# Transformer block with attention branches, convolution and product-key expert layer

A Trainium2 kernel in raw Bass, and a series of changes to it. Each change is traced through the code, then its result is given.

`build_schedule` writes the list STEPS, and the tensor, scalar and vector engines walk it in the same order. The sync engine streams weights through a ring of NW = 5 slots; tensor projects and scores, scalar evacuates and exponentiates, and vector reduces row maxima and combines branches. Score tiles rotate over the scb banks by `n % 3`, and heads 12 to 27 share four slots of Q2 and K2. The expert layer then runs 128 tiles: the first 64 are stored in `kept` while gate matrices are built from one-hot matmuls through `stage`, and the last 64 are paired with the kept ones to form the outputs. Counting semaphores order the handovers between engines and DMAs.

## The inputs

The reference program's inputs, by name, type and shape:

~~~text
x: float32 [1, 512, 1024]
mem: float32 [1, 256, 1024]
positions: int32 [1, 512]
norm_g: float32 [1, 1024]
w_in: float32 [1, 1024, 7328]
b_gate: float32 [1, 3072]
q_norm_g: float32 [1, 384]
w_uq: float32 [1, 384, 768]
kv_norm_g: float32 [1, 256]
w_ukv: float32 [1, 256, 1024]
q_head_g: float32 [1, 96]
k_head_g: float32 [1, 96]
conv_w: float32 [1, 3, 512]
conv_b: float32 [1, 512]
mem_norm_g: float32 [1, 1024]
w_mkv: float32 [1, 1024, 1024]
mem_q_g: float32 [1, 128]
mem_k_g: float32 [1, 128]
w_br_attn: float32 [1, 512, 1024]
w_br_conv: float32 [1, 512, 1024]
w_br_mem: float32 [1, 512, 1024]
w_out: float32 [1, 1024, 1024]
norm1_g_2: float32 [1, 1024]
w_in_2: float32 [1, 1024, 3080]
b_forget_2: float32 [1, 8]
w_out_2: float32 [1, 1024, 1024]
norm2_g_2: float32 [1, 1024]
peer_wq_2: float32 [1, 1024, 2048]
peer_subkeys_2: float32 [1, 8, 2, 128, 128]
peer_u_2: float32 [1, 16384, 1024]
peer_v_2: float32 [1, 16384, 1024]
normf_g_2: float32 [1024]
~~~

## The kernel

This version passes the check below. Parts that the changes do not touch are left out, as marked.

~~~python
from contextlib import ExitStack
import numpy as np
import concourse.bass as bass
from concourse import mybir
F32 = mybir.dt.float32
F32R = mybir.dt.float32r
BF16 = mybir.dt.bfloat16
U32 = mybir.dt.uint32
I32 = mybir.dt.int32
ALU = mybir.AluOpType
ACT = mybir.ActivationFunctionType
AX = mybir.AxisListType
P = 128
D = 1024
KD = D // P
T = 512
TB = T // P
MEM = 256
MB = MEM // P
HEADS = 8
QL, KVL = 3, 2
NOPE, ROPE = 64, 32
QKD = NOPE + ROPE
HALF = ROPE // 2
DH = 64
MEM_HEADS = 4
EPS = 1e-6
ATT2 = 16
TOPK = 16
NT = 128
NS = 64
NG = NT - NS
PEER_HEADS = 8
NKEYS = 128
NEG = -1e30
BIG = 3.0e38
COLS = {}
_n = 0
for _name, _k in (("norm", 8), ("qn", 3), ("kvn", 2), ("qh", 1), ("kh", 1), ("cw", 12), ("cb", 4), ("memn", 8),
                  ("mq", 1), ("mk", 1), ("bg", 24), ("norm1", 8), ("norm2", 8), ("bf", 1), ("invf", 1), ("eps", 1)):
    COLS[_name] = _n
    _n += _k
NCOLS = _n
CN = {}
_n = 0
for _name, _k in (("ident", 128), ("negid", 128), ("ones", 128), ("rot", 128), ("iota", 128), ("iota16", 16),
                  ("msf", 128), ("mtf", 128), ("msd", 512), ("mtd", 512), ("cnt", 512)):
    CN[_name] = _n
    _n += _k
NCONST = _n
NKEEP = CN["msf"]
LOADS = []
PROJ = []
STEPS = []
TEMPS = {}
POST_OF = []
def build_schedule():
    if STEPS:
        return
    def load(kind, i, n):
        LOADS.append((kind, i, n))
        return len(LOADS) - 1
    def proj(kind, i, loads, temp=False):
        n = len(PROJ)
        PROJ.append((kind, i, loads))
        if temp:
            TEMPS[n] = len(TEMPS)
            POST_OF.append(None)
        STEPS.append(("proj", n))
        return n
    posts = [0]
    def post(kind, i, ns):
        posts[0] += 1
        for n in ns:
            POST_OF[TEMPS[n]] = posts[0]
        STEPS.append(("post", kind, i, ns, posts[0]))
    def tile(kind, i, k, m, temp=False):
        return proj(kind, i, [load(kind, i, k * m)], temp)
    def pre_q(h):
        tile("uq", h, QL, QKD)
    def pre_k(h):
        tile("uk", h, KVL, NOPE)
    conv_ns = []
    def conv_part(c):
        conv_ns.append(tile("conv", c, KD, P, True))
        if c % 4 == 3:
            post("conv", c // 4, conv_ns[-4:])
# ... lines 88 to 98 left out
    L = load("uv", 0, KVL * 512)
# ... lines 100 to 102 left out
    def filler(k=1):
        for _ in range(k):
            if fill:
                conv_part(fill.pop(0))
    def prep_mla(h):
        yield lambda: pre_q(h)
        yield lambda: (pre_k(h), STEPS.append(("norm", f"q{h}")))
        yield lambda: STEPS.append(("norm", f"k{h}"))
        yield lambda: STEPS.append(("rope", h, 0))
        yield lambda: STEPS.append(("rope", h, 1))
# ... lines 113 to 119 left out
    for h in range(HEADS):
        nxt = prep_mla(h + 1) if h + 1 < HEADS else iter(())
        def more():
            f = next(nxt, None)
            if f:
                f()
# ... lines 126 to 148 left out
    for h in range(MEM_HEADS):
        tile("qm", h, KD, P)
    for h in range(MEM_HEADS):
        tile("mk", h, KD, P)
        STEPS.append(("norm", f"mq{h}"))
    Ls = [load("mv", c, 1024) for c in range(4)]
    for tb in range(MB):
        proj("mv", tb, Ls)
    for h in range(MEM_HEADS):
        STEPS.append(("norm", f"mk{h}"))
    def gate(i):
        n = tile("gate", i, KD, P, i < 4)
        if i < 4:
            post("gate", i, [n])
    for h in range(MEM_HEADS):
        a = HEADS + h
        for qb in range(TB):
            STEPS.append(("S", a, qb))
        gate(2 * h)
        STEPS.append(("M", a))
# ... lines 169 to 176 left out
    for f in range(KD):
        for b in range(3):
            L1 = load("rb", 3 * f + b, 12 * P)
            n1 = proj("r", 3 * f + b, [L1], True)
            n2 = proj("br", 3 * f + b, [L1], True)
            post("rb", 3 * f + b, [n1, n2])
    for f in range(KD):
        post("res", f, [tile("wo", f, KD, P, True)])
    STEPS.append(("norm", "x2"))
    post("forget", 0, [tile("wf", 0, KD, 8, True)])
    for g in range(2):
        if g == 0:
            Ls = [load("v2", c, 1024) for c in range(4)]
            for tb in range(TB):
                proj("v2", tb, Ls)
    def qk2(p, s):
        tile("qk2", 2 * p + s, KD, P)
    qk2(0, 0)
    qk2(0, 1)
    for qb in range(TB):
        STEPS.append(("S", 12, qb))
    qk2(1, 0)
    STEPS.append(("M", 12))
    for j in range(ATT2):
        a = 12 + j
        STEPS.append(("T", a, 0))
        STEPS.append(("T", a, 1))
        STEPS.append(("PV", a, 0))
        STEPS.append(("T", a, 2))
        STEPS.append(("PV", a, 1))
        STEPS.append(("T", a, 3))
        STEPS.append(("PV", a, 2))
        STEPS.append(("PV", a, 3))
        STEPS.append(("O", a))
        if j + 1 < ATT2:
            if j % 2 == 0:
                for qb in range(TB):
                    STEPS.append(("S", a + 1, qb))
                if j // 2 + 1 < 8:
                    qk2(j // 2 + 1, 1)
                STEPS.append(("M", a + 1))
            else:
                for qb in range(TB):
                    STEPS.append(("S", a + 1, qb))
                if j == 5:
                    Ls = [load("v2", 4 + c, 1024) for c in range(4)]
                    for tb in range(TB):
                        proj("v2", TB + tb, Ls)
                if j // 2 + 2 < 8:
                    qk2(j // 2 + 2, 0)
                STEPS.append(("M", a + 1))
    for f in range(KD):
        post("res2", f, [tile("wo2", f, KD, P, True)])
    STEPS.append(("norm", "h2"))
    STEPS.append(("high_h",))
    for i in range(2 * PEER_HEADS):
        tile("wq", i, KD, P)
        if i:
            STEPS.append(("keys", i - 1))
    STEPS.append(("keys", 2 * PEER_HEADS - 1))
def norm_shape(key):
    if key in ("x", "x2", "h2"):
        return KD, D, T
    if key == "mem":
        return KD, D, MEM
    if key == "ql":
        return QL, QL * P, T
    if key == "kvl":
        return KVL, KVL * P, T
# ... lines 246 to 250 left out
def program(nc, t_in, out):
    build_schedule()
    ctx = ExitStack()
    with ctx:
        def sem(name):
            return ctx.enter_context(nc.semaphore(name))
        SB = 52480
        LOW = 2 * KD * T + NKEEP + NCOLS + NCOLS % 2 + 960 + 3 * T
        def place(name, off, shape, dt):
            with nc.sbuf_tensor(name + "_before", [P, off], F32) if off else ExitStack():
                with nc.sbuf_tensor(name, [P] + shape, dt) as buffer:
                    return buffer
        low = place("low", 0, [LOW], F32)
        blocks = place("blocks", LOW, [SB - LOW], F32)
        TAIL = LOW + 16384 + 4096
        staged = place("staged", LOW, [16384], F32)
        v_raw = place("v_raw", LOW + 12288, [4, D], F32)
        tail = place("tail", TAIL, [SB - TAIL], F32)
        def region(off, n, k=None, of=None):
            at, base = of or ((low, 0) if off < LOW else (blocks, LOW))
            v = at[:, off - base:off - base + n]
            return v if k is None else v.rearrange("p (k n) -> p k n", k=k)
        xT = region(0, 4096, KD)
        hT = region(4096, 4096, KD)
# ... lines 275 to 289 left out
        NW = 5
        ring = region(o, NW * 1536, NW)
        o += NW * 1536
        NE = 6
# ... lines 294 to 301 left out
        PT = region(o, 4 * T, 4)
        o += 4 * T
        VA = region(o, 4096).rearrange("p (t h d) -> p t h d", t=TB, h=HEADS)
# ... lines 305 to 342 left out
        VB = region(R1 + 8192, 4096).rearrange("p (t h d) -> p t h d", t=TB, h=HEADS)
        assert R1 + 12288 <= o - (T + 2) - 3 * T - 8 - T
        def rt(off, n, k=None):
            return region(TAIL + off, n, k, (tail, TAIL))
        UR = rt(0, 4 * 1024, 4)
        AF = rt(8192, 4 * T, 4)
        pq = AF
        GR = rt(10240, 4 * T, 4)
# ... lines 351 to 370 left out
        VR = v_raw
# ... lines 372 to 384 left out
        def col(name, i=0, p0=0, p1=P):
            return cols[p0:p1, COLS[name] + i:COLS[name] + i + 1]
        bank = [ctx.enter_context(nc.psum_tensor(f"bank{i}", [P, T], F32)) for i in range(8)]
# ... lines 388 to 391 left out
        kept = nc.dram_tensor("kept_hidden", (NS, P, T), F32, kind="Internal").ap()
        gates = nc.dram_tensor("gates", (NKEYS, P, T), F32, kind="Internal").ap()
# ... lines 394 to 464 left out
        NORMS = [s[1] for s in STEPS if s[0] == "norm"]
# ... lines 466 to 472 left out
        for s in STEPS:
# ... lines 474 to 479 left out
            elif s[0] == "M":
                auxi[("M", s[1])] = n
                n += 1
            elif s[0] == "PV" and HEADS <= s[1] < 12 and s[2] == 0:
                auxi[("den", s[1])] = n
                n += 1
        tiles = [s for s in STEPS if s[0] in ("S", "T")]
        tile_no = {s: i for i, s in enumerate(tiles)}
        s_no = {s: i + 1 for i, s in enumerate(x for x in tiles if x[0] == "S")}
        t_no = {s: i + 1 for i, s in enumerate(x for x in tiles if x[0] == "T")}
        pv_no = {s[1:]: i + 1 for i, s in enumerate(x for x in STEPS if x[0] == "PV")}
        cnt_no = {s[1:]: i + 1 for i, s in enumerate(x for x in STEPS if x[0] == "T" and x[1] >= 20)}
        rope_no = {s[1:]: i + 1 for i, s in enumerate(x for x in STEPS if x[0] == "rope")}
        M_no = {s[1]: i + 1 for i, s in enumerate(x for x in STEPS if x[0] == "M")}
        O_no = {s[1]: i + 1 for i, s in enumerate(x for x in STEPS if x[0] == "O")}
        post_no = {s[1:3]: s[4] for s in STEPS if s[0] == "post"}
        last_use = {}
        for n, (_, _, loads) in enumerate(PROJ):
            for L in loads:
                last_use[L] = n
        def n_keys(a):
            return MB if HEADS <= a < 12 else TB
        def q0(a, kb):
            return kb * P if a >= 12 else 0
        def at_least(eng, sem, value):
            if not isinstance(value, int) or value > 0:
                eng.wait_ge(sem, value)
        def rounds(eng, n, body, first=False, last=False):
            a, b = int(first), n - int(last)
            if first:
                body(0, False)
            if b > a:
                with eng.Fori(a, b) as it:
                    body(it, False)
            if last:
                body(n - 1, True)
        block = ctx.enter_context(nc.Block())
        @block.sync
        def _(sp):
            sp.dma_start(xT, t_in["xT"]).then_inc(s_x, 16)
            sp.dma_start(cols, t_in["cols"]).then_inc(s_par, 16)
            sp.dma_start(const, t_in["const"][:, 0:NKEEP]).then_inc(s_const, 16)
            def weights(L):
                kind, i, n = LOADS[L]
                if L >= NW:
                    sp.wait_ge(s_proj, last_use[L - NW] + 1)
                sp.dma_start(ring[:, L % NW, 0:n], t_in[kind][i]).then_inc(s_w[L % NW], 16)
            for L in range(len(LOADS)):
                weights(L)
                if L == NW - 1:
                    sp.dma_start(craw, t_in["const"][:, NKEEP:NCONST]).then_inc(s_raw, 16)
                    sp.dma_start(pos_i[NOPE:QKD, :], t_in["pos"].to_broadcast([ROPE, T])).then_inc(s_pos, 16)
                    sp.dma_start(memT, t_in["memT"]).then_inc(s_mem, 16)
                if LOADS[L][:2] == ("wq", 0):
                    sp.wait_ge(s_O, len(O_no))
                    sp.dma_start(sk, t_in["sk"]).then_inc(s_sk, 16)
            def load_u(e, slot):
                at_least(sp, s_ulo, e - 3)
                sp.dma_start(UR[:, slot, :], t_in["uT"][bass.ds(e, 1)].rearrange("s p n -> p (s n)"))\
                    .then_inc(s_u[slot], 16)
            def keep(e, slot):
                sp.wait_ge(s_gelu, e + 1)
                sp.dma_start(kept[bass.ds(e, 1)].rearrange("s p n -> p (s n)"), AF[:, slot, :])\
                    .then_inc(s_kept[slot], 16)
            sp.wait_ge(s_proj, pi[("wo2", KD - 1)] + 1)
            for e in range(4):
                load_u(e, e)
            for tb in range(TB):
                def tiles_of_block(it, _):
                    for u in range(4):
                        keep(it * 4 + (16 * tb + u), u)
                        load_u(it * 4 + (16 * tb + u + 4), u)
                rounds(sp, 4, tiles_of_block)
                for u in range(2):
                    sp.wait_ge(s_ge[u], 16 * (tb + 1))
                for c in range(4):
                    sp.dma_start(gates[32 * c:32 * c + 32, :, tb * P:(tb + 1) * P].rearrange("i j t -> j i t"),
                                 stage[:, 32 * c:32 * c + 32, :]).then_inc(s_gst, 16)
                sp.wait_ge(s_gst, 64 * (tb + 1))
            for u in range(4):
                sp.wait_ge(s_kept[u], 16 * NS // 4)
            v2w = t_in["v"].rearrange("(w g) p n -> g p w n", w=2)
            g2w = gates.rearrange("(w g) p n -> g p w n", w=2)
            def load_group(g, half):
                at_least(sp, s_vlo, g * 2 - 2)
                sp.dma_start(VR[:, 2 * half:2 * half + 2, :], v2w[bass.ds(g, 1)].rearrange("s p w n -> p (s w) n"))\
                    .then_inc(s_v[half], 16)
                at_least(sp, s_act, g * 2 - 2)
                sp.dma_start(GR[:, 2 * half:2 * half + 2, :], g2w[bass.ds(g, 1)].rearrange("s p w n -> p (s w) n"))\
                    .then_inc(s_g[half], 16)
                at_least(sp, s_alo, g * 2 - 2)
                sp.dma_start(AF[:, 2 * half, :], kept[bass.ds(g, 1)].rearrange("s p n -> p (s n)"))\
                    .then_inc(s_h[half], 16)
            for u in range(2):
                sp.wait_ge(s_ge[u], T // 8)
            load_group(0, 0)
            load_group(1, 1)
            sp.dma_start(gf, t_in["gf"].to_broadcast([P, D])).then_inc(s_gf, 16)
            def group_loads(it, last):
                for q in range(4):
                    if not last:
                        load_u(it * 4 + (NS + q + 4), q)
                    if not last or q < 2:
                        load_group(it * 4 + (q + 2), q % 2)
            rounds(sp, NG // 4, group_loads, last=True)
            for tb in range(TB):
                sp.wait_ge(s_fin, tb + 1)
# ... lines 587 to 590 left out
        def _(pool):
# ... lines 592 to 595 left out
            nc.gpsimd.memset(zc[:, 0:T + 2], 0.0).then_inc(s_init, 1)
            pool.wait_ge(s_O, 12)
            nc.gpsimd.memset(Q2[NOPE:QKD, :, :], 0.0).then_inc(s_init2, 1)
            pool.wait_ge(s_init2, 1)
# ... lines 600 to 605 left out
            nc.gpsimd.memset(Q2[NOPE:NOPE + 1, :, :], 1.0).then_inc(s_init2, 1)
            for j in range(ATT2):
                a = 12 + j
                if j == 0:
# ... lines 610 to 614 left out
            pool.wait_ge(s_kb[3], 16 * 4)
            def low_u(e, slot):
                pool.wait_ge(s_uhi, e + 1)
                nc.gpsimd.tensor_tensor(U2[:, slot % 2, 1].rearrange("p k e -> p (k e)"), UR[:, slot, :],
                                        U2[:, slot % 2, 0].rearrange("p k e -> p (k e)").bitcast(F32),
                                        ALU.subtract).then_inc(s_ulo, 1)
            def low_v(e, slot):
                pool.wait_ge(s_vhi, e + 1)
                nc.gpsimd.tensor_tensor(V2[:, slot, 1], VR[:, slot, :], V2[:, slot, 0].bitcast(F32),
                                        ALU.subtract).then_inc(s_vlo, 1)
# ... lines 625 to 627 left out
            def low_parts(it, last):
                for q in range(4):
                    if not last or q < 2:
                        low_u(it * 4 + (NS + q + 2), (q + 2) % 4)
                    for w in range(2):
                        low_v(it * 8 + (2 * q + w), 2 * (q % 2) + w)
            rounds(pool, NG // 4, low_parts, last=True)
        @block.tensor
        def _(pe):
            mm = nc.tensor.matmul
            def need_aux(i):
                if i >= 2:
                    pe.wait_ge(s_auxfree[i % 2], i // 2)
            def proj(n):
# ... lines 642 to 648 left out
                def run(nk, m, rhs, N=T, base=0):
                    for k in range(nk):
                        last = mm(ps[0:m, 0:N], w[:, base + k * m:base + (k + 1) * m], rhs(k),
                                  start=(k == 0), stop=(k == nk - 1))
                    return last
                def tok(lhs, nk, chunk):
                    for k in range(nk):
                        L = loads[k // chunk]
                        last = mm(ps[:, :], lhs(k), ring[:, L % NW, (k % chunk) * T:(k % chunk + 1) * T],
                                  start=(k == 0), stop=(k == nk - 1))
                    return last
# ... lines 660 to 693 left out
                elif kind == "wo2":
                    pe.wait_ge(s_O, len(O_no))
                    last = run(KD, P, lambda k: oT[:, k, :])
                else:
# ... lines 698 to 714 left out
            def rope(h, which):
                i = auxi[("rope", h, which)]
                need_aux(i)
                pe.wait_ge(s_norm, norm_no[f"{'qk'[which]}{h}"])
                src = (qm1, km1)[which]
                mm(ax[i % 2][0:QKD, :], rot[0:QKD, 0:QKD], src[0:QKD, h % 2, :], start=True, stop=True)\
                    .then_inc(s_aux, 1)
            def operands(a):
                if a < HEADS:
                    return qm1[:, a % 2, :], km1[:, a % 2, :], QKD, QKD + 1
                if a < 12:
                    return mq[:, a - HEADS, :], mkT[:, a - HEADS, :], P, P
                return Q2[:, (a - 12) % 4, :], K2[:, (a - 12) % 4, :], NOPE + 1, QKD + 1
            def score_bank(step):
                n = tile_no[step]
                if n >= 3:
                    was = tiles[n - 3]
                    if was[0] == "S":
                        pe.wait_ge(s_max, s_no[was])
                    else:
                        pe.wait_ge(s_P, t_no[was])
                return scb[n % 3]
            def S(a, qb):
                q, k, K, _ = operands(a)
                if qb == 0:
# ... lines 740 to 743 left out
                    else:
                        p = (a - 12) // 2
                        pe.wait_ge(s_cast, 6)
                        pe.wait_ge(s_init2, 5)
                        pe.wait_ge(s_evac, pi[("qk2", 2 * p + 1)] + 1)
                        pe.wait_ge(s_kb[(a - 12) % 4], 16 * ((a - 12) // 4 + 1))
                ps = score_bank(("S", a, qb))
                N = (qb + 1) * P if a >= 12 else n_keys(a) * P
# ... lines 752 to 757 left out
            def M(a):
                i = auxi[("M", a)]
                need_aux(i)
                pe.wait_ge(s_max, s_no[("S", a, TB - 1)])
                for qb in range(TB):
                    last = mm(ax[i % 2][0:1, qb * P:(qb + 1) * P], mx[:, 4 * (a % 2) + qb:4 * (a % 2) + qb + 1],
                              negid, start=True, stop=True)
                last.then_inc(s_aux, 1)
# ... lines 766 to 781 left out
            def PV(a, kb):
# ... lines 783 to 786 left out
                if kb == 0 and a > 0:
                    pe.wait_ge(s_O, O_no[a] - 1)
                c0 = q0(a, kb)
                rhs = PT[:, kb, c0:T]
# ... lines 791 to 809 left out
            for s in STEPS:
                if s[0] == "proj":
                    proj(s[1])
                elif s[0] == "norm":
                    norm(s[1])
# ... lines 815 to 824 left out
                elif s[0] == "keys":
                    i = s[1]
                    if i == 0:
                        pe.wait_ge(s_sk, 16)
                    pe.wait_ge(s_evac, pi[("wq", i)] + 1)
                    if i >= 4:
                        pe.wait_ge(s_qe, i - 3)
                    for tb in range(TB):
                        last = mm(bank[3 + i % 4][:, tb * P:(tb + 1) * P], pq[:, i % 4, tb * P:(tb + 1) * P],
                                  sk[:, i, :], start=True, stop=True)
                    last.then_inc(s_qs, 1)
            pe.wait_ge(s_qe, 2 * PEER_HEADS)
            pe.wait_ge(s_evac, len(PROJ))
            for tb in range(TB):
                for dh in range(2):
                    for k in range(4):
                        last = nc.tensor.transpose(bank[2 * tb + dh][:, k * P:(k + 1) * P],
                                                   xT[:, 4 * dh + k, tb * P:(tb + 1) * P], ident)
            last.then_inc(s_hx, 1)
            pe.wait_ge(s_hxc, 8)
            def lists_out(tb):
                pe.wait_ge(s_tk, tb + 1)
                if tb >= 1:
                    pe.wait_ge(s_ltc, tb)
                for w in range(3):
                    last = nc.tensor.transpose(bank[4][:, w * P:(w + 1) * P], sel[:, w, :], ident)
                last.then_inc(s_lt, 1)
            def gate_group(n, u):
                pe.wait_ge(s_oh, n * 2 + (u + 1))
                at_least(pe, s_ge[u], n)
                for k in range(4):
                    last = mm(bank[2 + u][:, k * P:(k + 1) * P], ohring[:, u, 1, k, :], ohring[:, u, 0, k, :],
                              start=True, stop=True)
                last.then_inc(s_gm[u], 1)
            def hidden(e, slot):
                pe.wait_ge(s_ulo, e + 1)
                at_least(pe, s_gelu, e - 1)
                for k in range(KD):
                    for w, x in ((0, hh), (0, hl), (1, hh)):
                        last = mm(bank[slot % 2][:, :], U2[:, slot % 2, w, k, :], x[:, k, :],
                                  start=(k == 0 and x is hh and w == 0), stop=(k == KD - 1 and w == 1))
                last.then_inc(s_hid, 1)
            def outputs(g, half):
                pe.wait_ge(s_vlo, g * 2 + 2)
                pe.wait_ge(s_alo, g * 2 + 2)
                for u in range(8):
                    tb, dh = u // 2, u % 2
                    at_least(pe, s_ea, g * 8 + (u - 3))
                    for e in (2 * half, 2 * half + 1):
                        for wa, wv in ((0, 0), (0, 1), (1, 0)):
                            last = mm(bank[2 + u % 4][:, :], A2[:, e, wa, tb * P:(tb + 1) * P],
                                      V2[:, e, wv, dh * T:(dh + 1) * T],
                                      start=(e == 2 * half and wa == wv), stop=(e > 2 * half and wa == 1))
                    last.then_inc(s_eo, 1)
            pe.wait_ge(s_hl, KD)
            for tb in range(TB):
                rounds(pe, 2, lambda it, _: [hidden(it * 4 + (16 * tb + u), u) for u in range(4)], first=tb == 0)
                lists_out(tb)
                def with_gates(it, _):
                    for u in range(4):
                        hidden(it * 4 + (16 * tb + 8 + u), u)
                        for k in range(4):
                            gate_group(it * 8 + (16 * tb + 2 * u + k // 2), k % 2)
                rounds(pe, 2, with_gates, first=tb == 0)
            for u in range(2):
                pe.wait_ge(s_ge[u], T // 8)
            def group_products(it, first):
                for q in range(4):
                    hidden(it * 4 + (NS + q), q)
                    if not first or q:
                        outputs(it * 4 + (q - 1), (q - 1) % 2)
            group_products(0, True)
            with pe.Fori(1, NG // 4) as it:
                group_products(it, False)
            outputs(NG - 1, 1)
        @block.scalar
        def _(act):
            A = nc.scalar.activation
            chain = [0]
            def link(ins):
                chain[0] += 1
                ins.then_inc(s_rc, 1)
                act.wait_ge(s_rc, chain[0])
            def cast():
              act.wait_ge(s_raw, 16)
              act.wait_ge(s_const, 16)
              for dst, name, n in ((msf, "msf", 128), (mtf, "mtf", 128), (msd, "msd", 512), (mtd, "mtd", 512),
                                 (cnt, "cnt", 512)):
                c = CN[name] - NKEEP
                nc.scalar.copy(dst, craw[:, c:c + n]).then_inc(s_cast, 1)
              nc.scalar.copy(idb, ident).then_inc(s_cast, 1)
            def evac(n):
# ... lines 917 to 919 left out
                if n in TEMPS:
                    j = TEMPS[n]
                    dst = ebuf[:, j % NE, :]
                    if j >= NE:
                        act.wait_ge(s_post, POST_OF[j - NE])
                    if kind == "conv" and i == 0:
                        act.wait_ge(s_tab, 1)
                    if kind == "r" and i == 0:
                        act.wait_ge(s_par, 16)
                    if kind == "gate" or (kind == "conv" and i % 4 == 3):
                        A(dst, ps[:, :], ACT.Silu).then_inc(s_evac, 1)
                    elif kind == "r":
# ... lines 932 to 947 left out
                elif kind in ("uv", "v2"):
# ... lines 949 to 952 left out
                    V = VB if i >= TB else VA
# ... lines 954 to 978 left out
            def square_summed(j):
                key = max((k for k in sq0 if sq0[k] <= j), key=lambda k: sq0[k])
                if j == sq0[key] + norm_shape(key)[0] - 1:
                    act.wait_ge(s_aux, auxi[("norm", key)] + 1)
                else:
                    act.wait_ge(s_squsd, j + 1 - sum(1 for k in sq0 if sq0[k] + norm_shape(k)[0] - 1 <= j))
            def norm(key):
# ... lines 986 to 1028 left out
                act.wait_ge(s_auxfree[i % 2], i // 2 + 1)
                A(r, r, ACT.Exp, scale=-0.5).then_inc(s_rs, 1)
            def rope_tables():
                act.wait_ge(s_cos, 1)
                A(sinT[NOPE:QKD, :], rtmp[NOPE:QKD, :], ACT.Sin).then_inc(s_tab, 1)
                act.wait_ge(s_cos, 2)
                A(cosT[NOPE:QKD, :], cosT[NOPE:QKD, :], ACT.Sin).then_inc(s_tab, 1)
# ... lines 1036 to 1047 left out
            def T_(a, kb):
                act.wait_ge(s_T, t_no[("T", a, kb)])
                if a > 0:
                    act.wait_ge(s_PV, pv_no[(a - 1, min(kb, n_keys(a - 1) - 1))])
                c0 = q0(a, kb)
                scale = QKD ** -0.5 if a < HEADS else P ** -0.5 if a < 12 else 1.0
                n = tile_no[("T", a, kb)]
                A(PT[:, kb, c0:T], scb[n % 3][:, c0:T], ACT.Exp, scale=scale).then_inc(s_P, 1)
            def forget(n):
                act.wait_ge(s_fmag, 1)
                link(A(zsm[0:8, 1, :], zsm[0:8, 1, :], ACT.Exp))
                A(zsm[0:8, 1, :], zsm[0:8, 1, :], ACT.Ln, bias=1.0).then_inc(s_fch, 1)
            for s in STEPS:
                if s[0] == "proj":
                    evac(s[1])
                elif s[0] == "norm":
# ... lines 1064 to 1070 left out
                elif s[0] == "T":
                    T_(s[1], s[2])
                elif s[0] == "post" and s[1] == "forget":
                    forget(s[3][0])
                elif s[0] == "high_h":
# ... lines 1076 to 1085 left out
            for b in range(8):
                nc.scalar.copy(xT[:, b, :], bank[b][:, :]).then_inc(s_hxc, 1)
            def high_u(e, slot):
                act.wait_ge(s_u[slot], (e - slot) * 4 + 16)
                at_least(act, s_hid, e - 1)
                nc.scalar.copy(U2[:, slot % 2, 0].rearrange("p k e -> p (k e)"), UR[:, slot, :]).then_inc(s_uhi, 1)
            def kept_tile(e, slot):
                act.wait_ge(s_hid, e + 1)
                at_least(act, s_kept[slot], (e - slot) * 4)
                A(AF[:, slot, :], bank[slot % 2][:, :], ACT.Gelu).then_inc(s_gelu, 1)
                high_u(e + 2, (slot + 2) % 4)
            def copy_group(tb, n, u, t):
                act.wait_ge(s_gm[u], n + 1)
                nc.scalar.copy(stage[:, :, bass.ds(t, 4)].rearrange("p i t -> p t i"),
                               bank[2 + u][:, :].rearrange("p (t i) -> p t i", t=4)).then_inc(s_ge[u], 1)
            high_u(0, 0)
            high_u(1, 1)
            for tb in range(TB):
                for u in range(4):
                    kept_tile(16 * tb + u, u)
                act.wait_ge(s_sm, tb + 1)
                A(ee, ee, ACT.Exp).then_inc(s_ex, 1)
                for u in range(4):
                    kept_tile(16 * tb + 4 + u, u)
                act.wait_ge(s_lt, tb + 1)
                nc.scalar.copy(lists[:, :, tb * P:(tb + 1) * P],
                               bank[4][:, 0:3 * P].rearrange("p (w t) -> p w t", w=3)).then_inc(s_ltc, 1)
                if tb:
                    act.wait_ge(s_gst, 64 * tb)
                def with_gates(it, _):
                    for u in range(4):
                        kept_tile(it * 4 + (16 * tb + 8 + u), u)
                        for k in range(4):
                            copy_group(tb, it * 8 + (16 * tb + 2 * u + k // 2), k % 2, it * 64 + (16 * u + 4 * k))
                rounds(act, 2, with_gates, first=tb == 0)
            for u in range(4):
                act.wait_ge(s_kept[u], 16 * NS // 4)
            act.wait_ge(s_gst, 64 * TB)
            def expert_groups(it, last):
                for q in range(4):
                    g, half = it * 4 + q, q % 2
                    act.wait_ge(s_v[half], it * 32 + (16 * (q // 2) + 16))
                    at_least(act, s_eo, g * 8 - 8)
                    for w in range(2):
                        nc.scalar.copy(V2[:, 2 * half + w, 0], VR[:, 2 * half + w, :]).then_inc(s_vhi, 1)
                    act.wait_ge(s_act, g * 2 + 1)
                    nc.scalar.copy(A2[:, 2 * half, 0], AF[:, 2 * half, :]).then_inc(s_ahi, 1)
                    act.wait_ge(s_hid, g + (NS + 1))
                    at_least(act, s_alo, g * 2 - 2)
                    A(AF[:, 2 * half + 1, :], bank[q % 2][:, :], ACT.Gelu).then_inc(s_gelu, 1)
                    if not last or q < 2:
                        high_u(g + (NS + 2), (q + 2) % 4)
                    act.wait_ge(s_act, g * 2 + 2)
                    nc.scalar.copy(A2[:, 2 * half + 1, 0], AF[:, 2 * half + 1, :]).then_inc(s_ahi, 1)
            rounds(act, NG // 4, expert_groups, first=True, last=True)
            for tb in range(TB):
                act.wait_ge(s_ea, NG * 8)
# ... lines 1143 to 1146 left out
                act.wait_ge(s_fsq, 3 * tb + 2)
                A(fss[:, 8 + tb:9 + tb], fss[:, 4 + tb:5 + tb], ACT.Exp, scale=-0.5).then_inc(s_fsq, 1)
        @block.vector
        def _(dve):
            V = nc.vector
            chain = [0]
            def link(ins):
                chain[0] += 1
                ins.then_inc(s_d, 1)
                dve.wait_ge(s_d, chain[0])
            ended = {}
            def end(ins, s, name):
                ended[name] = (s, ended.pop(name, (s, 0))[1] + 1)
                ins.then_inc(s, 1)
            def settle():
                if ended:
                    dve.wait_ge(*list(ended.values())[-1])
            dve.wait_ge(s_par, 16)
            dve.wait_ge(s_const, 16)
            def norm(key):
                nk, width, N = norm_shape(key)
                rows = min(width, P)
                j = norm_no[key]
                dve.wait_ge(s_rs, j)
# ... lines 1171 to 1196 left out
            def rope_tables():
                R = slice(NOPE, QKD)
# ... lines 1199 to 1207 left out
                for which, dst in ((0, t1), (1, t2)):
# ... lines 1209 to 1217 left out
                    if which:
                        link(V.tensor_scalar(dst, dst, np.pi / 2, None, ALU.add))
                    V.tensor_scalar(dst, dst, 3.1415925, -3.1415925, ALU.min, ALU.max).then_inc(s_cos, 1)
            def rope(h, which):
                i = auxi[("rope", h, which)]
                R = slice(NOPE, QKD)
# ... lines 1224 to 1229 left out
            def S(a, qb):
                n = tile_no[("S", a, qb)]
                dve.wait_ge(s_S, s_no[("S", a, qb)])
                N = (qb + 1) * P if a >= 12 else n_keys(a) * P
                c = 4 * (a % 2) + qb
                V.tensor_reduce(mx[:, c:c + 1], scb[n % 3][:, 0:N], AX.X, ALU.max).then_inc(s_max, 1)
            def count(a, kb):
                dve.wait_ge(s_P, t_no[("T", a, kb)])
                c0 = q0(a, kb)
                V.tensor_tensor(PT[:, kb, c0:T], PT[:, kb, c0:T], cnt[:, 0:T - c0], ALU.mult).then_inc(s_Pc, 1)
# ... lines 1240 to 1253 left out
            def post(kind, i, ns):
                for n in ns:
                    dve.wait_ge(s_evac, n + 1)
                e = [ebuf[:, TEMPS[n] % NE, :] for n in ns]
                if kind == "conv":
                    c, u, b, g = e
                    if i == 0:
                        dve.wait_ge(s_init, 3)
                    z, w = zc, cwork
                    link(V.tensor_tensor(z[:, 1:T + 1], c, u, ALU.mult))
                    link(V.tensor_scalar(w[:, 0, :], z[:, 0:T], col("cw", i), None, ALU.mult))
                    link(V.scalar_tensor_tensor(w[:, 0, :], z[:, 1:T + 1], col("cw", 4 + i), w[:, 0, :],
                                                ALU.mult, ALU.add))
                    link(V.scalar_tensor_tensor(w[:, 0, :], z[:, 2:T + 2], col("cw", 8 + i), w[:, 0, :],
                                                ALU.mult, ALU.add))
                    link(V.scalar_tensor_tensor(w[:, 0, :], w[:, 0, :], col("cb", i), b, ALU.add, ALU.mult))
                    end(V.tensor_tensor(oT[:, 4 + i, :], w[:, 0, :], g, ALU.mult), s_post, "s_post")
                elif kind == "gate":
                    dve.wait_ge(s_O, HEADS)
                    end(V.tensor_tensor(oT[:, i, :], oT[:, i, :], e[0], ALU.mult), s_post, "s_post")
                elif kind == "mgate":
                    dve.wait_ge(s_O, HEADS + MEM_HEADS)
                    dve.wait_ge(s_evac, pi[("gate", 7)] + 1)
                    end(V.tensor_tensor(oT[:, 8 + i, :], oT[:, 8 + i, :], memgate[:, i, :], ALU.mult), s_post, "s_post")
                elif kind == "rb":
                    f, b = i // 3, i % 3
                    if b == 0:
                        end(V.tensor_tensor(yT[:, f, :], e[0], e[1], ALU.mult), s_post, "s_post")
                    else:
                        link(V.tensor_tensor(dtmp, e[0], e[1], ALU.mult))
                        end(V.tensor_tensor(yT[:, f, :], yT[:, f, :], dtmp, ALU.add), s_post, "s_post")
                    dve.wait_ge(s_post, post_no[("rb", i)])
                elif kind in ("res", "res2"):
                    end(V.tensor_tensor(xT[:, i, :], xT[:, i, :], e[0], ALU.add), s_post, "s_post")
                else:
                    assert kind == "forget"
                    z = e[0][0:8, :]
                    z0, z1, z2 = zsm[0:8, 0, :], zsm[0:8, 1, :], zsm[0:8, 2, :]
                    link(V.tensor_scalar(z0, z, 0.0, None, ALU.max))
                    V.scalar_tensor_tensor(z1, z, 0.0, z0, ALU.min, ALU.subtract).then_inc(s_fmag, 1)
                    dve.wait_ge(s_fch, 1)
                    link(V.scalar_tensor_tensor(z0, z, 0.0, z1, ALU.min, ALU.subtract))
                    link(V.tensor_scalar(z0, z0, -1.0, None, ALU.mult))
                    link(V.memset(z1, 1.0))
                    end(V.tensor_tensor_scan(z2, z1, z0, 0.0, ALU.mult, ALU.add), s_post, "s_post")
# ... lines 1299 to 1335 left out
            for k in range(KD):
                dve.wait_ge(s_hh, k + 1)
                dve.wait_ge(s_proj, len(PROJ))
                V.tensor_tensor(hl[:, k, :], hT[:, k, :], hh[:, k, :].bitcast(F32), ALU.subtract).then_inc(s_hl, 1)
            def retrieve(tb):
# ... lines 1341 to 1363 left out
                if tb >= 1:
                    dve.wait_ge(s_lt, tb)
                V.tensor_tensor(e3, cs, cs[:, :, 0:1].to_broadcast([P, 8, 16]), ALU.subtract).then_inc(s_sm, 1)
                cif = ci.rearrange("p h k -> p (h k)")
                for w in range(2):
# ... lines 1369 to 1379 left out
                    link(V.tensor_reduce(sel[:, w, :], q3, AX.X, ALU.add))
                dve.wait_ge(s_ex, tb + 1)
                link(V.tensor_reduce(es[:, 0:8], e3, AX.X, ALU.add))
                link(V.reciprocal(es[:, 8:16], es[:, 0:8]))
                V.tensor_tensor(sel[:, 2, :].rearrange("p (h k) -> p h k", h=8), e3,
                                es[:, 8:16].unsqueeze(2).to_broadcast([P, 8, 16]), ALU.mult).then_inc(s_tk, 1)
            def onehots(n, u, t):
                at_least(dve, s_gm[u], n)
                for k in range(4):
                    V.tensor_scalar(ohring[:, u, 0, k, :], iota, lists[:, 0, bass.ds(t + k, 1)],
                                    lists[:, 2, bass.ds(t + k, 1)], ALU.is_equal, ALU.mult)
                    ins = V.tensor_scalar(ohring[:, u, 1, k, :], iota, lists[:, 1, bass.ds(t + k, 1)], None,
                                          ALU.is_equal)
                ins.then_inc(s_oh, 1)
# ... lines 1394 to 1398 left out
            def gated(g, half, it, q):
                for w in range(2):
                    slot = 2 * half + w
                    if w == 0:
                        dve.wait_ge(s_g[half], it * 32 + (16 * (q // 2) + 16))
                        dve.wait_ge(s_h[half], it * 32 + (16 * (q // 2) + 16))
                    else:
                        dve.wait_ge(s_gelu, g + (NS + 1))
                    V.tensor_tensor(AF[:, slot, :], AF[:, slot, :], GR[:, slot, :], ALU.mult).then_inc(s_act, 1)
                    dve.wait_ge(s_ahi, g * 2 + (w + 1))
                    V.tensor_tensor(A2[:, slot, 1], AF[:, slot, :], A2[:, slot, 0].bitcast(F32), ALU.subtract)\
                        .then_inc(s_alo, 1)
            def add_outputs(g):
                for u in range(8):
                    dve.wait_ge(s_eo, g * 8 + (u + 1))
                    V.tensor_tensor(xT[:, u, :], xT[:, u, :], bank[2 + u % 4][:, :], ALU.add).then_inc(s_ea, 1)
            dve.wait_ge(s_hxc, 8)
            def expert_groups(it, first):
                for q in range(4):
                    gated(it * 4 + q, q % 2, it, q)
                    if not first or q:
                        add_outputs(it * 4 + (q - 1))
# ... lines 1421 to 1429 left out
def _tiles(np_, w, cols_per_tile):
    K, F = w.shape
    t = w.reshape(K // 128, 128, F // cols_per_tile, cols_per_tile).transpose(2, 1, 0, 3)
    return np_.ascontiguousarray(t).reshape(F // cols_per_tile, 128, -1)
def _rows(np_, w, per):
    K, F = w.shape
    t = w.reshape(K // 128 // per, per, 128, F).transpose(0, 2, 1, 3)
    return np_.ascontiguousarray(t).reshape(K // 128 // per, 128, per * F)
def _cols(np_, v):
    return np_.ascontiguousarray(v.reshape(-1, 128).T)
def _pad(np_, v, n=128):
    c = np_.zeros((n, 1), v.dtype)
    c[:v.shape[0], 0] = v
    return c
# ... lines 1444 to 1457 left out
    def patterns(x):
        return ((x >= 0) & (x <= 128)).astype(int) + ((x >= 0) & (x % 4 == 0)) + ((x >= 0) & (x % 16 == 0))
# ... lines 1460 to 1463 left out
def kernel(**inputs):
# ... lines 1465 to 1515 left out
    for name, x in arrays.items():
        x = _np.ascontiguousarray(x)
        feed[f"in_{name}"] = x
        t_in[name] = nc.dram_tensor(f"in_{name}", x.shape, _mybir.dt.from_np(x.dtype), kind="ExternalInput").ap()
    out = nc.dram_tensor("out_0", (512, 1024), _mybir.dt.float32, kind="ExternalOutput").ap()
# ... lines 1521 to 1524 left out
~~~

## The check

Each version is built for the chip and then run in the instruction-level simulator with its race detector on. The run must end, and the outputs must be finite and agree with the reference within bounds. A version can fail by a data race (a PSUM bank conflict among them), a semaphore race, a deadlock, NaN or inf, wrong values, a read of memory that it has not written, or a refusal by the build. The simulator fills memory that was never written with NaN and refuses most reads of bytes that still belong to an earlier tile.

## Change 1, to the kernel above

~~~diff
--- before.py
+++ after.py
@@ -29,6 +29,9 @@
 TOPK = 16
 NT = 128
 NS = 64
+FREE = (8, 6, 6, 6)
+GATED = 8
+START = [sum(FREE[:i]) + GATED * i for i in range(5)]
 NG = NT - NS
 PEER_HEADS = 8
 NKEYS = 128
@@ -541,21 +544,32 @@
                 sp.wait_ge(s_gelu, e + 1)
                 sp.dma_start(kept[bass.ds(e, 1)].rearrange("s p n -> p (s n)"), AF[:, slot, :])\
                     .then_inc(s_kept[slot], 16)
+            def tile(e, slot=None):
+                slot = e % 4 if slot is None else slot
+                keep(e, slot)
+                load_u(e + 4, slot)
+            def store_gates(tb, parts):
+                for c in parts:
+                    sp.dma_start(gates[16 * c:16 * c + 16, :, tb * P:(tb + 1) * P].rearrange("i j t -> j i t"),
+                                 stage[:, 16 * c:16 * c + 16, :]).then_inc(s_gst, 16)
             sp.wait_ge(s_proj, pi[("wo2", KD - 1)] + 1)
             for e in range(4):
                 load_u(e, e)
             for tb in range(TB):
-                def tiles_of_block(it, _):
+                for i in range(FREE[tb]):
+                    if tb:
+                        store_gates(tb - 1, range(3 * i, min(3 * i + 3, 8)))
+                    tile(START[tb] + i)
+                def gated_tiles(it, _):
                     for u in range(4):
-                        keep(it * 4 + (16 * tb + u), u)
-                        load_u(it * 4 + (16 * tb + u + 4), u)
-                rounds(sp, 4, tiles_of_block)
+                        tile(it * 4 + (START[tb] + FREE[tb] + u), (START[tb] + FREE[tb] + u) % 4)
+                rounds(sp, GATED // 4, gated_tiles)
                 for u in range(2):
                     sp.wait_ge(s_ge[u], 16 * (tb + 1))
-                for c in range(4):
-                    sp.dma_start(gates[32 * c:32 * c + 32, :, tb * P:(tb + 1) * P].rearrange("i j t -> j i t"),
-                                 stage[:, 32 * c:32 * c + 32, :]).then_inc(s_gst, 16)
-                sp.wait_ge(s_gst, 64 * (tb + 1))
+            for i, e in enumerate(range(START[TB], NS)):
+                store_gates(TB - 1, range(3 * i, min(3 * i + 3, 8)))
+                tile(e)
+            sp.wait_ge(s_gst, 128 * TB)
             for u in range(4):
                 sp.wait_ge(s_kept[u], 16 * NS // 4)
             v2w = t_in["v"].rearrange("(w g) p n -> g p w n", w=2)
@@ -856,10 +870,12 @@
                     last = mm(bank[2 + u][:, k * P:(k + 1) * P], ohring[:, u, 1, k, :], ohring[:, u, 0, k, :],
                               start=True, stop=True)
                 last.then_inc(s_gm[u], 1)
-            def hidden(e, slot):
+            def hidden(e, slot, between=None):
                 pe.wait_ge(s_ulo, e + 1)
                 at_least(pe, s_gelu, e - 1)
                 for k in range(KD):
+                    if between and k % 2 == 0:
+                        between(k // 2)
                     for w, x in ((0, hh), (0, hl), (1, hh)):
                         last = mm(bank[slot % 2][:, :], U2[:, slot % 2, w, k, :], x[:, k, :],
                                   start=(k == 0 and x is hh and w == 0), stop=(k == KD - 1 and w == 1))
@@ -878,14 +894,16 @@
                     last.then_inc(s_eo, 1)
             pe.wait_ge(s_hl, KD)
             for tb in range(TB):
-                rounds(pe, 2, lambda it, _: [hidden(it * 4 + (16 * tb + u), u) for u in range(4)], first=tb == 0)
+                for e in range(START[tb], START[tb] + FREE[tb]):
+                    hidden(e, e)
                 lists_out(tb)
                 def with_gates(it, _):
                     for u in range(4):
-                        hidden(it * 4 + (16 * tb + 8 + u), u)
-                        for k in range(4):
-                            gate_group(it * 8 + (16 * tb + 2 * u + k // 2), k % 2)
-                rounds(pe, 2, with_gates, first=tb == 0)
+                        hidden(it * 4 + (START[tb] + FREE[tb] + u), START[tb] + FREE[tb] + u,
+                               lambda k: gate_group(it * 8 + (16 * tb + 2 * u + k // 2), k % 2))
+                rounds(pe, GATED // 4, with_gates, first=tb == 0)
+            for e in range(START[TB], NS):
+                hidden(e, e)
             for u in range(2):
                 pe.wait_ge(s_ge[u], T // 8)
             def group_products(it, first):
@@ -1101,26 +1119,27 @@
             high_u(0, 0)
             high_u(1, 1)
             for tb in range(TB):
-                for u in range(4):
-                    kept_tile(16 * tb + u, u)
-                act.wait_ge(s_sm, tb + 1)
-                A(ee, ee, ACT.Exp).then_inc(s_ex, 1)
-                for u in range(4):
-                    kept_tile(16 * tb + 4 + u, u)
+                for i in range(FREE[tb]):
+                    if i == 4:
+                        act.wait_ge(s_sm, tb + 1)
+                        A(ee, ee, ACT.Exp).then_inc(s_ex, 1)
+                    kept_tile(START[tb] + i, (START[tb] + i) % 4)
                 act.wait_ge(s_lt, tb + 1)
                 nc.scalar.copy(lists[:, :, tb * P:(tb + 1) * P],
                                bank[4][:, 0:3 * P].rearrange("p (w t) -> p w t", w=3)).then_inc(s_ltc, 1)
                 if tb:
-                    act.wait_ge(s_gst, 64 * tb)
+                    act.wait_ge(s_gst, 128 * tb)
                 def with_gates(it, _):
                     for u in range(4):
-                        kept_tile(it * 4 + (16 * tb + 8 + u), u)
                         for k in range(4):
                             copy_group(tb, it * 8 + (16 * tb + 2 * u + k // 2), k % 2, it * 64 + (16 * u + 4 * k))
-                rounds(act, 2, with_gates, first=tb == 0)
+                        kept_tile(it * 4 + (START[tb] + FREE[tb] + u), (START[tb] + FREE[tb] + u) % 4)
+                rounds(act, GATED // 4, with_gates, first=tb == 0)
+            for e in range(START[TB], NS):
+                kept_tile(e, e % 4)
             for u in range(4):
                 act.wait_ge(s_kept[u], 16 * NS // 4)
-            act.wait_ge(s_gst, 64 * TB)
+            act.wait_ge(s_gst, 128 * TB)
             def expert_groups(it, last):
                 for q in range(4):
                     g, half = it * 4 + q, q % 2
~~~

The change splits each block's expert tiles into FREE and GATED ones, runs gate_group between the matmul steps of hidden, and stores stage in eight parts during the next block's tiles. Two things are to be checked: whether the waits on s_gm, s_ge, s_hid and s_gelu can all be met in the new orders of hidden, copy_group and kept_tile, and whether copy_group overwrites stage only after all eight stores have finished.

`hidden` calls `between(k // 2)` at k = 0, 2, 4 and 6, so `gate_group` runs four times per gated tile, 16 times per bank and block, and 64 times per bank in all, which is `T // 8`. It writes bank 2 or 3, the tile bank 0 or 1. `gate_group(n, u)` needs s_ge[u] at n, raised by copies 0 to n - 1. Scalar runs tile e's four copies after `kept_tile(e - 1)`, which needs s_hid at e from the tile already finished, and before `kept_tile(e)`. `hidden(e)` needs s_gelu at e - 1, from tile e - 2. Each wait names work queued earlier, so all can be met.

START is 0, 16, 30, 44, 58. Sync issues parts 0–2, 3–5 and 6–7 ahead of the next block's first three free tiles, whose `kept_tile` calls do not wait for s_gst. Eight stores give 128, and scalar waits for `128 * tb` before the first copy. By the Trainium skill's page "DMA: Bandwidth & Descriptors", the full increments mean that the data has landed. Block tb's own stores follow `sp.wait_ge(s_ge[u], 16 * (tb + 1))`, so they cannot fill that count early.

Verdict: it passes the check.

Result: the version passed the check.

## Change 2, on top of change 1

~~~diff
--- before.py
+++ after.py
@@ -202,32 +202,33 @@
     STEPS.append(("M", 12))
     for j in range(ATT2):
         a = 12 + j
+        more = [("S", a + 1, qb) for qb in range(TB)] if j + 1 < ATT2 else []
+        def between():
+            if more:
+                STEPS.append(more.pop(0))
         STEPS.append(("T", a, 0))
+        between()
         STEPS.append(("T", a, 1))
         STEPS.append(("PV", a, 0))
+        between()
         STEPS.append(("T", a, 2))
         STEPS.append(("PV", a, 1))
+        between()
         STEPS.append(("T", a, 3))
         STEPS.append(("PV", a, 2))
+        between()
         STEPS.append(("PV", a, 3))
         STEPS.append(("O", a))
         if j + 1 < ATT2:
-            if j % 2 == 0:
-                for qb in range(TB):
-                    STEPS.append(("S", a + 1, qb))
-                if j // 2 + 1 < 8:
-                    qk2(j // 2 + 1, 1)
-                STEPS.append(("M", a + 1))
-            else:
-                for qb in range(TB):
-                    STEPS.append(("S", a + 1, qb))
-                if j == 5:
-                    Ls = [load("v2", 4 + c, 1024) for c in range(4)]
-                    for tb in range(TB):
-                        proj("v2", TB + tb, Ls)
-                if j // 2 + 2 < 8:
-                    qk2(j // 2 + 2, 0)
-                STEPS.append(("M", a + 1))
+            if j == 5:
+                Ls = [load("v2", 4 + c, 1024) for c in range(4)]
+                for tb in range(TB):
+                    proj("v2", TB + tb, Ls)
+            if j % 2 == 0 and j // 2 + 1 < 8:
+                qk2(j // 2 + 1, 1)
+            elif j % 2 == 1 and j // 2 + 2 < 8:
+                qk2(j // 2 + 2, 0)
+            STEPS.append(("M", a + 1))
     for f in range(KD):
         post("res2", f, [tile("wo2", f, KD, P, True)])
     STEPS.append(("norm", "h2"))
~~~

The change places the four S steps of head a + 1 between the T and PV steps of head a, and keeps the v2 and qk2 projections and M after O. Two things are to be checked: whether the Q2 and K2 slots that S(a + 1) reads are filled by steps that come earlier, and whether score_bank's waits on s_max and s_P protect each scb bank in the mixed order of S and T.

`S` of head a reads slot `(a - 12) % 4` and waits in s_evac for qk2 tile 2p + 1, with p = (a - 12) // 2. S(13) needs pair 0, projected before the loop. qk2(1, 1) follows O(12), ahead of S(14) at j = 1. qk2(2, 0) follows O(13) and qk2(2, 1) follows O(14), ahead of S(16) at j = 3. Pair 2 refills slots 0 and 1, whose last readers are T(12) and T(13). Those matmuls precede the projection on tensor, and the Trainium skill's page "TensorE: Matmul & The Clock Gate" has matmuls complete in program order. The pattern ends with qk2(7, 1) after O(24), ahead of S(26) at j = 13.

`tiles`, s_no and t_no are built from STEPS, the order in which vector raises s_max and scalar raises s_P. In T(13, 0), S(14, 0), T(13, 1), S(14, 1), T(13, 2), the step S(14, 1) shares a bank with T(13, 0) and waits in s_P; T(13, 2) shares one with S(14, 0) and waits in s_max. Every awaited reader is three tiles back. S(14) fills mx columns 0–3, while head 13 keeps 4–7.

Verdict: it passes the check.

Result: the version passed the check.

## Change 3, on top of change 1

~~~diff
--- before.py
+++ after.py
@@ -202,13 +202,21 @@
     STEPS.append(("M", 12))
     for j in range(ATT2):
         a = 12 + j
+        more = [("S", a + 1, qb) for qb in range(TB)] if j + 1 < ATT2 else []
+        def between():
+            if more:
+                STEPS.append(more.pop(0))
         STEPS.append(("T", a, 0))
+        between()
         STEPS.append(("T", a, 1))
         STEPS.append(("PV", a, 0))
+        between()
         STEPS.append(("T", a, 2))
         STEPS.append(("PV", a, 1))
+        between()
         STEPS.append(("T", a, 3))
         STEPS.append(("PV", a, 2))
+        between()
         STEPS.append(("PV", a, 3))
         STEPS.append(("O", a))
         if j + 1 < ATT2:
~~~

The change inserts the S steps of head a + 1 between the T and PV steps of head a, and leaves the S loops after O as they are. Two things are to be checked: whether the Q2 and K2 slots of head a + 1 are filled before its first S, and whether tile_no and s_no give every executed S step the scb bank and semaphore counts that match its position.

S(13) reads slot 1 and waits for qk2(0, 1), projected before S(12). S(14) first appears at j = 1, after qk2(1, 1), which follows O(12). The slots are filled in time.

STEPS now holds every S of head 13 twice: once between the T and PV steps of head 12 and once after O(12). `tile_no` and `s_no` are dictionaries keyed by the step, so the later copy overwrites the earlier one. Let c be the number of S steps up to S(12, 3), and N0 the index of T(12, 0) in `tiles`. The first copies are tiles N0 + 1, + 3, + 5 and + 7, the second N0 + 8 to N0 + 11. Hence `tile_no` of S(13, 0) is N0 + 8, and `s_no` of S(13, qb) is c + 5 + qb.

When tensor reaches the first S(13, 0), `score_bank` looks at `tiles[n - 3]`, which is tile N0 + 5, S(13, 2), and waits for s_max at c + 7. s_max stands at c. Vector, at the first S(13, 0), waits for s_S at c + 5, while tensor has issued only c. Tensor waits for vector's reductions and vector for tensor's scores: a deadlock.

Verdict: it deadlocks.

Result: the version deadlocked.

~~~text
DeadlockException: Deadlock detected!
simulate(): machine quiescent with 21 timeline(s) still parked — deadlock:
  Core 0: PE waits for DVE, DVE waits for PE.
  The program has branches, so an instruction said to be still to come may never run.
  Core 0: PE is stuck at I-2885 (Matmult, kernel.py:774): row_maxima_done (Sem127) is 52 and must be >= 59. DVE I-10447 (TensorReduce, kernel.py:1262) would add 1, but DVE is stuck at it; 119 more instructions would add to it.
  Core 0: DVE is stuck at I-10447 (TensorReduce, kernel.py:1262): sc
~~~
